# A change to a kernel

A Trainium2 kernel in Tile. Each change is traced through the code before it is run; then its result is given, and at the end why.

## The inputs

From the reference program:

~~~python
D_MODEL = 1024
BATCH = 1
SEQ = 1024
DEPTH = 1
DEC_BATCH = 1
DEC_SEQ = 256
PAST_LEN = 128
GRID_W = 64
NA_HEADS = 8
NA_HEAD_DIM = 64
NA_WIDTH = NA_HEADS * NA_HEAD_DIM
NA_WIN_ROWS = 8
NA_WIN_COLS = 16
RW_HEADS = 8
RW_HEAD_DIM = 64
RW_WIDTH = RW_HEADS * RW_HEAD_DIM
DECAY_LORA = 64
AAA_LORA = 64
GATE_LORA = 160
MEM_TOKENS = 256
MEM_HEADS = 4
MEM_HEAD_DIM = 128
MEM_WIDTH = MEM_HEADS * MEM_HEAD_DIM
BRANCH_WIDTH = 512
N_BRANCH = 3
D_FF = 2816
RMS_EPS = 1e-6
GN_EPS = 64e-5
RW_COLS = 3 * RW_WIDTH + 2 * DECAY_LORA + 2 * AAA_LORA + GATE_LORA
IN_COLS = 3 * NA_WIDTH + RW_COLS + MEM_WIDTH + N_BRANCH * D_MODEL
kernel_name = 'hybrid_natten_rwkv7_memory_encoder'
~~~

The reference program's inputs, by name, type and shape:

~~~text
x_prompt: float32 [1, 1024, 1024]
x_sample: float32 [1, 256, 1024]
mem_prompt: float32 [1, 256, 1024]
mem_sample: float32 [1, 256, 1024]
attn_norm: float32 [1, 1024]
w_in: float32 [1, 1024, 7072]
na_rpb: float32 [1, 8, 15, 31]
rw_conv: float32 [1, 3, 1952]
rw_decay0: float32 [1, 2, 512]
rw_decay2: float32 [1, 2, 64, 512]
rw_a0: float32 [1, 2, 512]
rw_a2: float32 [1, 2, 64, 512]
rw_g2: float32 [1, 160, 512]
rw_k_k: float32 [1, 512]
rw_k_a: float32 [1, 512]
rw_r_k: float32 [1, 8, 64]
rw_lnx_w: float32 [1, 512]
rw_lnx_b: float32 [1, 512]
mem_norm: float32 [1, 1024]
w_mem_kv: float32 [1, 1024, 1024]
w_branch: float32 [1, 3, 512, 1024]
w_out: float32 [1, 1024, 1024]
ffn_norm: float32 [1, 1024]
w_up: float32 [1, 1024, 5632]
ffn_conv: float32 [1, 3, 5632]
ffn_conv_b: float32 [1, 5632]
w_down: float32 [1, 2816, 1024]
final_norm: float32 [1024]
~~~

## The kernel

This version passes the check below. Parts that the changes do not touch are left out, as marked.

~~~python
import numpy as np
from contextlib import ExitStack, contextmanager, nullcontext
from itertools import chain
import concourse.bass as bass
import concourse.tile as tile
from concourse import mybir
F32 = mybir.dt.float32
F32R = mybir.dt.float32r
F16 = mybir.dt.float16
AF = mybir.ActivationFunctionType
ALU = mybir.AluOpType
AX = mybir.AxisListType
PSUM = bass.MemoryType.PSUM
# ... lines 14 to 57 left out
CONV_IDX = {n: i for i, n in enumerate(sorted(CONV_COL, key=lambda n: BLK[n]))}
def make_consts():
    c = {}
    c["ident"] = np.eye(128, dtype=np.float32)
# ... lines 62 to 73 left out
        same = (j[:, None] // (2 * b)) == (j[None, :] // (2 * b))
# ... lines 75 to 92 left out
def lay_out(a):
# ... lines 94 to 114 left out
    o["rw_decay2"] = f(a["rw_decay2"][0].reshape(128, 512))
    o["rw_a2"] = f(a["rw_a2"][0].reshape(128, 512))
# ... lines 117 to 126 left out
class Builder:
    def __init__(self, tc, ins, outs):
        self.tc, self.nc, self.ins, self.outs = tc, tc.nc, ins, outs
    def load_consts(self, ctx):
        nc, a = self.nc, self.ins
        self.cp = cp = ctx.enter_context(self.pool("consts"))
        def ld(name, shape, dt=F32, eng=None):
            t = cp.tile(shape, dt, name="c_" + name)
            (eng or nc.sync).dma_start(t, a[name])
            return t
        self.ident = ld("ident", [128, 128])
        self.attn_norm = ld("attn_norm", [128, 8])
        self.mem_norm = ld("mem_norm", [128, 8])
        self.ffn_norm = ld("ffn_norm", [128, 8])
# ... lines 141 to 144 left out
    def split(self, hi, lo, src, eng=None):
        nc = self.nc
        nc.scalar.copy(hi, src)
        (eng or nc.vector).tensor_sub(lo, src, hi.bitcast(F32))
    def weight_block(self, src, kt=8):
# ... lines 150 to 152 left out
        for k in range(0, kt, 4):
            raw = self.rawp.tile([128, 4, 128], F32, tag="wraw", name="wraw", bufs=self.rawn)
            nc.sync.dma_start(raw, src[:, k:k + 4])
            self.split(hi[:, k:k + 4], lo[:, k:k + 4], raw)
        return hi, lo
    def dense_steps(self, src, xhi, xlo, evac, kt=8, tok=TOK):
        nc = self.nc
        whi, wlo = self.weight_block(src, kt)
# ... lines 161 to 205 left out
    def transpose_split(self, xs, gain, hi, lo, c0, psp, tag):
        nc = self.nc
        n = 128 * len(xs)
        for k in range(8):
            ps = psp.tile([128, 512], F32, tag=tag, name="ps_" + tag)
            for i, x in enumerate(xs):
                nc.tensor.transpose(ps[:, 128 * i:128 * i + 128], x[:, 128 * k:128 * k + 128], self.ident)
            h, l = hi[k][:, c0:c0 + n], lo[k][:, c0:c0 + n]
            nc.scalar.activation(h, ps[:, :n], AF.Copy, scale=gain[:, k:k + 1])
            nc.vector.scalar_tensor_tensor(l, in0=ps[:, :n], scalar=gain[:, k:k + 1], in1=h.bitcast(F32),
                                           op0=ALU.mult, op1=ALU.subtract)
    def norm_T(self, rows, gain, hi, lo, pool, psp, first=False):
        nc = self.nc
        for g in range(0, len(rows), 4):
            xs = []
            for r in rows[g:g + 4]:
                x = pool.tile([128, D], F32, tag="nx", name="nx", bufs=6)
                with self.tc.high_priority() if first else nullcontext():
                    nc.sync.dma_start(x, r)
                rs = self.rms_rows(pool, x, "n")
                nc.gpsimd.tensor_scalar(x, x, scalar1=rs, scalar2=1.0, op0=ALU.mult, op1=ALU.mult)
                xs.append(x)
            self.transpose_split(xs, gain, hi, lo, 128 * g, psp, "d")
            yield
    def raw_pool(self, ctx, name, bufs):
        self.rawp, self.rawn = ctx.enter_context(self.pool("raw" + name)), bufs
    def pool(self, name, bufs=1, **kw):
        return self.tc.tile_pool(name=name, bufs=bufs, reuse_waits="tile", **kw)
    def build(self):
        nc, tc, a = self.nc, self.tc, self.ins
        self.x_rows = [a["x_prompt"][128 * i:128 * i + 128] for i in range(8)] + \
                      [a["x_sample"][128 * i:128 * i + 128] for i in range(2)]
        with ExitStack() as ctx:
            self.load_consts(ctx)
            self.dr = ctx.enter_context(tc.tile_pool(name="dram", bufs=1, space=DRAM))
            self.H = ctx.enter_context(self.pool("hT", side="right")).tile([128, 16 * T], F32R, name="hT")
            wx = ExitStack()
            self.wp = wx.enter_context(self.pool("wp", 2, side="right"))
            self.GT = [self.dr.tile([128, T], F32, name="GT%d" % i) for i in range(24)]
            bx = ExitStack()
            self.bp = bx.enter_context(self.pool("bonus"))
            self.hhi, self.hlo = [[self.H[:, T * k:T * k + T] for k in range(i, i + 8)] for i in (0, 8)]
            self.st = bx.enter_context(self.pool("nap"))
            self.raw_pool(bx, "r", 2)
            raws = self.rawp, self.rawn
            with ExitStack() as cx:
                self.rc = cx.enter_context(self.pool("rc"))
                with self.pool("ps1", 4, space=PSUM) as self.psd, ExitStack() as rx:
                    self.raw_pool(rx, "p", 6)
                    self.part_mem_project()
                    self.part_rw_project()
                self.rawp, self.rawn = raws
                self.psd = bx.enter_context(self.pool("ps2", 2, space=PSUM))
                self.part_rwkv()
            self.part_attention()
            bx.close()
            mx = ExitStack()
            first = self.part_merge(mx)
            self.X2 = [self.dr.tile([128, D], F32, name="X2_%d" % i) for i in range(10)]
            self.AD = [[self.dr.tile([128, 5, n, 128], F32, name="AD%d_%d" % (u, f)) for f, n in F_GROUPS] for u in range(2)]
            ux = ExitStack()
            self.xk = ux.enter_context(self.pool("xk"))
            (_, n0), (_, n1) = PARTS
            self.X0, x1 = [self.xk.tile([128, 8 * n0], F32, tag="xk%d" % i, name="xk%d" % i) for i in range(2)]
            self.X2K = self.xk.tile([128, 16 * n1], F32, name="xk2")
            rows = lambda x, n: x.rearrange("p (k w) -> p k w", k=8)
            self.xz = [[rows(self.X0, n0), rows(x1, n0)], [rows(self.X2K[:, 8 * n1 * u:8 * n1 * u + 8 * n1], n1) for u in range(2)]]
            self.raw_pool(ux, "w", 5)
            with wx, mx:
                self.part_out(first)
            h2 = ctx.enter_context(self.pool("h2", side="right"))
            self.H2 = h2.tile([128, 15360], F32R, name="h2T")
            self.fw = [h2.tile([128, 2, 512], F32R, name="fw0")]
            self.part_ffn(ux)
    def merged(self, part, k, t0, n):
        u, r = divmod(t0, 640)
        z = r >= PARTS[1][0]
        t, w = PARTS[z]
        c = 32 * t + (8 * part + k) * 2 * w + u * w + r - t
        return self.H[:, c:c + n]
    def rwkv_consts(self):
        nc, a, rc = self.nc, self.ins, self.rc
        def ld(name, shape, dt=F32):
            t = rc.tile(shape, dt, name="c_" + name)
            nc.sync.dma_start(t, a[name])
            return t
# ... lines 292 to 299 stand in the diff
        self.ident16 = ld("ident16", [128, 128], F16)
        d0 = ld("rw_decay0", [128, 2, 4])
        a0 = ld("rw_a0", [128, 2, 4])
        ka = ld("rw_k_a", [128, 4])
        self.d0h = rc.tile([128, 2, 4], F32, name="d0h")
        nc.vector.tensor_scalar_mul(self.d0h, d0, 0.5)
        self.a0h = rc.tile([128, 2, 4], F32, name="a0h")
        nc.vector.tensor_scalar_mul(self.a0h, a0, 0.5)
        self.kah = rc.tile([128, 4], F32, name="kah")
        nc.vector.tensor_scalar_mul(self.kah, ka, 0.5)
        self.kao = rc.tile([128, 4], F32, name="kao")
        nc.vector.tensor_scalar(self.kao, ka, scalar1=-0.5, scalar2=1.0, op0=ALU.mult, op1=ALU.add)
        dr = self.dr
        self.RKV = [[dr.tile([128, 4, 256], F32, name="RKV%d_%d" % (p, s)) for s in range(5)] for p in range(4)]
        self.VR = [dr.tile([128, 20, 2, 64], F32, name="VR%d" % p) for p in range(4)]
        self.Y = [[dr.tile([128, 20, 64], F32, name="Y%d_%d" % (d, p)) for p in range(4)] for d in range(2)]
        self.bonus = self.bp.tile([128, 2, 4, 10, 2], F32, name="bonus")
        rk = ld("rw_r_k", [128, 4])
        self.rk = rc.tile([128, 4, 2], F32, name="rk2")
        nc.vector.tensor_mul(self.rk, self.headones[:, 0::64].unsqueeze(1).broadcast_to((128, 4, 2)),
                             rk.unsqueeze(2).broadcast_to((128, 4, 2)))
        self.LW = [dr.tile([128, 2, 256], F32, name="LW%d" % s) for s in range(5)]
        self.G = [dr.tile([128, T], F32, name="G%d" % p) for p in range(4)]
    def part_rw_project(self):
        nc, tc, a = self.nc, self.tc, self.ins
        with self.pool("rwp", 2) as pool, self.pool("psn", 2, space=PSUM) as pss, self.pool("psv", 2, space=PSUM) as psv:
            sel = pool.tile([20, 10, 128], F32, name="sel", bufs=1)
            nc.sync.dma_start(sel, a["sel"])
            zb = [pool.tile([128, TPAD], F32, name="zb%d" % i, bufs=1) for i in range(2)]
            for z in zb:
                for c in (0, TP + 1, TP + 2, TPAD - 1):
                    nc.gpsimd.memset(z[:, c:c + 1], 0.0)
            vst = [pool.tile([128, 4, 2, 64], F32, name="vst%d" % i, bufs=1) for i in range(4)]
            for v in vst:
                nc.gpsimd.memset(v, 0.0)
            nv = 0
            g2 = pool.tile([128, 512], F32, name="g2", bufs=1)
            nc.sync.dma_start(g2, a["rw_g2"][0:128])
            g2t = pool.tile([128, 512], F32, name="g2t", bufs=1)
            nc.sync.dma_start(g2t[96:128], a["rw_g2"][128:160])
            count = [0]
            def conv(name, out):
                z = zb[count[0] % 2]
                count[0] += 1
                def evac(ps, t0, n):
                    nc.scalar.copy(z[:, pcol(t0):pcol(t0) + n], ps)
                self.dense(a["w_in"][BLK[name]], self.hhi, self.hlo, evac)
                w = self.rw_conv[:, CONV_IDX[name], :]
                m = TPAD - 2
                nc.scalar.activation(out[:, 1:1 + m], z[:, 1:1 + m], AF.Copy, scale=w[:, 1:2])
                nc.vector.scalar_tensor_tensor(out[:, 1:1 + m], in0=z[:, 0:m], scalar=w[:, 0:1],
                                               in1=out[:, 1:1 + m], op0=ALU.mult, op1=ALU.add)
                nc.vector.scalar_tensor_tensor(out[:, 1:1 + m], in0=z[:, 2:2 + m], scalar=w[:, 2:3],
                                               in1=out[:, 1:1 + m], op0=ALU.mult, op1=ALU.add)
            inner = slice(1, TPAD - 1)
            cv = lambda n: pool.tile([128, TPAD], F32, tag="cv", name="cv" + n, bufs=7)
            xw = cv("xw")
            conv("xw", xw)
            nc.scalar.activation(xw[:, inner], xw[:, inner], AF.Tanh)
            xa = cv("xa")
            conv("xa", xa)
            for s in range(5):
                c = pcol(256 * s)
                nc.sync.dma_start(self.LW[s][:, 0], xw[:, c:c + 256])
                nc.sync.dma_start(self.LW[s][:, 1], xa[:, c:c + 256])
            xg = cv("xg")
            conv("xg", xg)
            nc.scalar.activation(xg[:, inner], xg[:, inner], AF.Tanh, scale=0.5)
            nc.gpsimd.tensor_scalar(xg[:, inner], xg[:, inner], scalar1=0.5, scalar2=0.5, op0=ALU.mult, op1=ALU.add)
            xt = cv("xt")
            conv("xt", xt)
            nc.scalar.activation(xt[96:128, inner], xt[96:128, inner], AF.Tanh, scale=0.5)
            nc.gpsimd.tensor_scalar(xt[96:128, inner], xt[96:128, inner], scalar1=0.5, scalar2=0.5, op0=ALU.mult,
                                    op1=ALU.add)
            for p in range(4):
                for t0, n in TOK:
                    ps = pss.tile([128, 512], F32, tag="s", name="ps_g")
                    c = pcol(t0)
                    nc.tensor.matmul(ps[:, :n], lhsT=g2[:, 128 * p:128 * p + 128], rhs=xg[:, c:c + n],
                                     start=True, stop=False)
                    nc.tensor.matmul(ps[:, :n], lhsT=g2t[96:128, 128 * p:128 * p + 128], rhs=xt[96:128, c:c + n],
                                     start=False, stop=True)
                    gs = pool.tile([128, 512], F32, tag="gs", name="gs", bufs=2)
                    nc.vector.tensor_copy(gs[:, :n], ps[:, :n])
                    nc.sync.dma_start(self.G[p][:, t0:t0 + n], gs[:, :n])
            for p in range(4):
                r, k, v, kk, sq = (cv(n) for n in ("r", "k", "v", "kk", "sq"))
                conv("k%d" % p, k)
                nc.vector.tensor_scalar_mul(kk[:, inner], k[:, inner], self.k_k[:, p:p + 1])
                nc.scalar.activation(sq[:, inner], kk[:, inner], AF.Square)
                pq = pss.tile([128, 512], F32, tag="s", name="ps_ss")
                for j in range(10):
                    c = pcol(128 * j)
                    nc.tensor.matmul(pq[:, 2 * j:2 * j + 2], lhsT=sq[:, c:c + 128], rhs=self.headones[:, 0::64],
                                     start=True, stop=True)
                small = lambda n: pool.tile([128, 20], F32, tag=n, name=n, bufs=2)
                m, rt, rs = small("km"), small("kq"), small("kr")
                nc.vector.tensor_scalar_max(m, pq[:, 0:20], 1e-24)
                nc.scalar.activation(rt, m, AF.Sqrt)
                nc.vector.reciprocal(rs, rt)
                self.rsqrt_step(rs, m, pool, "k", [128, 20])
                conv("v%d" % p, v)
                pr = pss.tile([128, 512], F32, tag="s", name="ps_rs")
                nc.tensor.transpose(pr[0:20, 0:128], rs, self.ident)
                rr = pool.tile([32, 128], F32, tag="krr", name="krr", bufs=2)
                nc.scalar.activation(rr[0:20], pr[0:20, 0:128], AF.Copy, scale=-1.0)
                for t0, n in TOK:
                    pb = pss.tile([128, 512], F32, tag="s", name="ps_kb")
                    for j in range(n // 128):
                        nc.tensor.matmul(pb[:, 128 * j:128 * j + 128], lhsT=sel[:, t0 // 128 + j, :], rhs=rr[0:20],
                                         start=True, stop=True)
                    c = pcol(t0)
                    nc.vector.tensor_mul(kk[:, c:c + n], kk[:, c:c + n], pb[:, :n])
                conv("r%d" % p, r)
                for s in range(5):
                    c = pcol(256 * s)
                    for i, x in enumerate((kk, r, k, v)):
                        nc.sync.dma_start(self.RKV[p][s][:, i, :], x[:, c:c + 256])
                    ps = psv.tile([128, 512], F32, tag="v", name="ps_vt")
                    for j in range(4):
                        nc.tensor.transpose(ps[0:64, 128 * j:128 * j + 128], v[:, c + 64 * j:c + 64 * j + 64],
                                            self.ident)
                    vt = vst[nv % 4]
                    nv += 1
                    pv = ps[0:64].rearrange("p (j h i) -> p j h i", j=4, h=2)
                    nc.scalar.copy(vt[64:128, :, 0, :], pv[:, :, 0, :])
                    nc.vector.tensor_copy(vt[0:64, :, 1, :], pv[:, :, 1, :])
                    nc.sync.dma_start(self.VR[p][:, 4 * s:4 * s + 4], vt)
    def part_rwkv(self):
# ... lines 429 to 436 stand in the diff
            self.LT = [pool.tile([128, 4, 128], F32, name="LT_%d" % i, bufs=1) for i in range(2)]
            for t in self.L1 + self.LT:
                nc.gpsimd.memset(t, 0.0)
            self.item_no = 0
            fwd = [0, 1, 2, 3, 4]
            bwd = [3, 2, 1, 0, 4]
            work = []
            for p in range(4):
                for i in range(5):
                    work.append((p, 0, fwd[i]))
                    work.append((p, 1, bwd[i]))
            state = {}
            prev = None
            self.filler = chain(self.na_steps(), self.gate_steps(self.st, range(RWKV_GATES + ATTENTION_GATES)))
            self.owed, self.filled = 0.0, 0
            steps = 9.0 * (16 + RWKV_GATES) / len(work)
            for w in work:
                it = self.rw_prepare(pool, *w)
                self.fill(steps * FILL_PREPARE)
                if prev is not None:
                    self.rw_chain(pool, prev, state)
                self.fill(steps * (FILL_ALL - FILL_PREPARE))
                prev = it
            self.rw_chain(pool, prev, state)
    def rw_prepare(self, pool, p, d, s):
        nc = self.nc
        i = self.item_no
        self.item_no += 1
        L1, LT = self.L1[i % 3], self.LT[i % 2]
        tl = lambda shape, tag, dt=F32, bufs=2: pool.tile(shape, dt, tag=tag, name=tag, bufs=bufs)
        pc = slice(128 * p, 128 * p + 128)
        dl = slice(64 * d, 64 * d + 64)
        kr = tl([128, 3, 256], "kr")
# ... lines 470 to 482 stand in the diff
        sg = th[:, 0]
        nc.gpsimd.tensor_scalar(sg, sg, scalar1=1.0, scalar2=1.0, op0=ALU.mult, op1=ALU.add)
        cc = tl([128, 2, 256], "cc", bufs=1)
        if d == 0:
            nc.vector.tensor_tensor_scan(cc[:, 1], data0=self.reset, data1=sg, initial=0.0,
                                         op0=ALU.mult, op1=ALU.add)
        else:
            nc.vector.tensor_tensor_scan(cc[:, 1, ::-1], data0=self.reset, data1=sg[:, ::-1],
                                         initial=0.0, op0=ALU.mult, op1=ALU.add)
        nc.gpsimd.tensor_sub(cc[:, 0], cc[:, 1], sg)
        E2 = tl([128, 4, 64], "E2", bufs=1)
        nc.scalar.activation(E2, cc[:, 1].rearrange("p (c s) -> p c s", c=4), AF.Exp, scale=KAPPA)
        nc.scalar.activation(cc, cc, AF.Exp, scale=-KAPPA)
        E01 = cc.rearrange("p x (c s) -> p c x s", c=4)
        end = 63 if d == 0 else 0
        wC = tl([128, 4], "wC", bufs=4)
        nc.gpsimd.tensor_copy(wC, E01[:, :, 1, end])
        krc = kr.rearrange("p x (c s) -> p c x s", c=4)
        nc.vector.tensor_mul(L1[0:64, :, 0, :].rearrange("p c (x s) -> p c x s", x=2), E01[0:64], krc[0:64, :, 0:2, :])
        nc.vector.tensor_mul(L1[64:128, :, 1, :].rearrange("p c (x s) -> p c x s", x=2)[:, :, ::-1, :], E01[64:128],
                             krc[64:128, :, 0:2, :])
        b = tl([128, 4, 64], "b", bufs=1)
        bf = b.rearrange("p c s -> p (c s)")
        nc.gpsimd.tensor_scalar(bf, th[:, 1], scalar1=-0.5, scalar2=-0.5, op0=ALU.mult, op1=ALU.add)
        nc.gpsimd.tensor_mul(bf, bf, kr[:, 0])
        kd = tl([128, 256], "kd", bufs=1)
        nc.gpsimd.tensor_scalar(kd, th[:, 1], scalar1=self.kah[:, p:p + 1], scalar2=self.kao[:, p:p + 1],
                                op0=ALU.mult, op1=ALU.add)
        nc.vector.tensor_mul(kd, kd, kr[:, 2])
        rb = tl([128, 256], "rb", bufs=1)
        nc.gpsimd.tensor_mul(rb, kd, kr[:, 1])
        BK = tl([128, 4, 3, 64], "BK", bufs=1)
        bb = lambda t: t.unsqueeze(2).broadcast_to((128, 4, 2, 64))
        nc.vector.tensor_mul(BK[:, :, 0::2, :], bb(b), bb(E2))
        nc.vector.tensor_mul(BK[:, :, 1, :], kd.rearrange("p (c s) -> p c s", c=4), E2)
# ... lines 518 to 523 stand in the diff
            nc.tensor.matmul(gE[:, 128 * c:128 * c + 128], lhsT=BK[0:64, c, 0:2, :].rearrange("p x s -> p (x s)"),
                             rhs=L1[0:64, c, 0, :], start=True, stop=True)
        for c in range(4):
            nc.tensor.matmul(gO[:, 128 * c:128 * c + 128], lhsT=BK[64:128, c, 1:3, :].rearrange("p x s -> p (x s)"),
                             rhs=L1[64:128, c, 1, :], start=True, stop=True)
        gE = gE.rearrange("p (c x t) -> p c x t", c=4, x=2)
# ... lines 530 to 552 stand in the diff
        nc.scalar.copy(f(Lh), f(LT))
        Ll = tl([128, 4, 128], "Ll", F16, bufs=2)
        nc.gpsimd.tensor_sub(f(Ll), f(LT), f(Lh))
        XT = tl([128, 4, 128], "XT%d" % (i % 2), F16, bufs=2)
        nc.vector.tensor_mul(XT, Lh, bc(self.lev[:, d, 0, :]))
        nc.vector.tensor_add(XT, XT, bc(self.ident16))
        X = tl([128, 4, 128], "X%d" % (i % 2), F16, bufs=2)
        nc.vector.transpose(f(X), f(XT))
        for l in range(1, 6):
            Lk = tl([128, 4, 128], "Lk%d" % (i % 2), F16, bufs=1)
            nc.gpsimd.tensor_mul(Lk, Lh, bc(self.lev[:, d, l, :]))
            py = self.psi.tile([128, 4, 128], F32, tag="i%d" % (i % 2), name="ps_y")
            for c in range(4):
                nc.tensor.matmul(py[:, c, :], lhsT=Lk[:, c, :], rhs=X[:, c, :], start=True, stop=True)
            Yl = tl([128, 4, 128], "Yl%d" % (i % 2), F16, bufs=1)
            nc.scalar.copy(Yl, py)
            px = self.psi.tile([128, 4, 128], F32, tag="i%d" % (i % 2), name="ps_x")
            for c in range(4):
                nc.tensor.matmul(px[:, c, :], lhsT=XT[:, c, :], rhs=Yl[:, c, :], start=True, stop=True)
            X2 = tl([128, 4, 128], "X%d" % (i % 2), F16, bufs=2)
            nc.scalar.copy(f(X2), f(px))
            nc.vector.tensor_add(f(X2), f(X), f(X2))
            XT2 = tl([128, 4, 128], "XT%d" % (i % 2), F16, bufs=2)
            if l < 5:
                nc.vector.transpose(f(XT2), f(X2))
            else:
                pt = self.psi.tile([128, 4, 128], F16, tag="i%d" % (i % 2), name="ps_xt")
                for c in range(4):
                    nc.tensor.transpose(pt[:, c, :], X2[:, c, :], self.ident16)
                nc.scalar.copy(f(XT2), f(pt))
            X, XT = X2, XT2
        IX = tl([128, 4, 128], "IX", F16, bufs=1)
        nc.vector.tensor_sub(IX, bc(self.ident16), X)
        pe = self.psi.tile([128, 4, 128], F32, tag="i%d" % (i % 2), name="ps_e")
        for c in range(4):
            nc.tensor.matmul(pe[:, c, :], lhsT=Lh[:, c, :], rhs=X[:, c, :], start=True, stop=False)
            nc.tensor.matmul(pe[:, c, :], lhsT=Ll[:, c, :], rhs=X[:, c, :], start=False, stop=True)
        Er = IX
        nc.vector.tensor_add(f(Er), f(IX), f(pe))
        pe = self.psi.tile([128, 4, 128], F32, tag="i%d" % (i % 2), name="ps_n")
        for c in range(4):
            nc.tensor.matmul(pe[:, c, :], lhsT=Er[:, c, :], rhs=XT[:, c, :], start=True, stop=True)
        TT = tl([128, 4, 128], "TT", bufs=2)
        nc.vector.tensor_add(f(TT), f(XT), f(pe))
        return dict(p=p, d=d, s=s, L1=L1, L3=L3, TT=TT, R=R, wC=wC)
    def rw_chain(self, pool, it, state):
        nc = self.nc
        p, d, s = it["p"], it["d"], it["s"]
        L1, L3, TT, R, wC = (it[n] for n in ("L1", "L3", "TT", "R", "wC"))
        order = range(4) if d == 0 else range(3, -1, -1)
        first = s == 4 or (s == 0 if d == 0 else s == 3)
        last = s == 4 or (s == 3 if d == 0 else s == 0)
        Ys = pool.tile([128, 4, 64], F32, tag="Ys", name="Ys", bufs=2)
        order = list(order)
        for n, c in enumerate(order):
            if n == 0:
                if first:
                    nc.gpsimd.memset(R[0:64, c, 0, :], 0.0)
                    nc.gpsimd.memset(R[64:128, c, 1, :], 0.0)
                else:
                    S = state.pop((p, d))
                    nc.scalar.copy(R[0:64, c, 0, :], S[0:64])
                    nc.vector.tensor_copy(R[64:128, c, 1, :], S[64:128])
            ps = self.psc.tile([128, 3, 2, 64], F32, tag="c", name="ps_c")
            for h in range(2):
                nc.tensor.matmul(ps[:, 0, h, :], lhsT=L1[:, c, h, :], rhs=R[:, c, h, :], start=True, stop=True)
            Q = pool.tile([128, 2, 64], F32, tag="Q", name="Q", bufs=4)
            nc.scalar.copy(Q, ps[:, 0])
            nc.tensor.matmul(ps[:, 1].rearrange("p h i -> p (h i)"), lhsT=TT[:, c, :],
                             rhs=Q.rearrange("p h i -> p (h i)"), start=True, stop=True)
            more = n < 3 or not last
            if more:
                SW = pool.tile([128, 64], F32, tag="SW", name="SW", bufs=2)
                nc.gpsimd.tensor_scalar(SW[0:64], R[0:64, c, 0, :], scalar1=wC[0:64, c:c + 1], scalar2=1.0,
                                        op0=ALU.mult, op1=ALU.mult)
                nc.gpsimd.tensor_scalar(SW[64:128], R[64:128, c, 1, :], scalar1=wC[64:128, c:c + 1], scalar2=1.0,
                                        op0=ALU.mult, op1=ALU.mult)
            nc.scalar.copy(R[0:64, c, 0, :], ps[0:64, 1, 0, :])
            nc.vector.tensor_copy(R[64:128, c, 1, :], ps[64:128, 1, 1, :])
            for h in range(2):
                nc.tensor.matmul(ps[:, 2, h, :], lhsT=L3[:, c, h, :], rhs=R[:, c, h, :], start=True, stop=True)
# ... lines 634 to 646 left out
    def part_mem_project(self):
# ... lines 648 to 651 left out
        with self.pool("mp") as pool:
# ... lines 653 to 662 left out
            def values(h):
                def evac(ps, t0, n):
                    v = pool.tile([128, 512], F32, tag="mh", name="mv", bufs=2)
                    nc.scalar.copy(v, ps)
# ... lines 667 to 669 left out
            with self.pool("pn") as pn, self.pool("psA", 4, space=PSUM) as psp:
# ... lines 671 to 679 left out
    def token_major(self, dst, src, n):
        nc = self.nc
        for j in range(0, n // 128, 4):
            m = min(4, n // 128 - j)
            pt = self.pst.tile([128, 4, 128], F32, tag="t", name="ps_tm")
            for i in range(m):
                nc.tensor.transpose(pt[:, i], src[:, 128 * (j + i):128 * (j + i) + 128], self.ident)
            nc.scalar.copy(dst[:, j:j + m], pt[:, :m])
    def na_steps(self):
# ... lines 689 to 703 left out
        def value_out(dst):
            def evac(ps, t0, n):
                v = pool.tile([128, 512], F32, tag="s0", name="sv", bufs=2)
                nc.scalar.copy(v[:, :n], ps)
# ... lines 708 to 724 left out
    def part_attention(self):
# ... lines 726 to 732 left out
        with ExitStack() as cx:
            pool = cx.enter_context(self.pool("at", 2))
            self.pss = cx.enter_context(self.pool("pss", 2, space=PSUM))
            self.pso = cx.enter_context(self.pool("pso", 1, space=PSUM))
            self.pst = cx.enter_context(self.pool("pst", 1, space=PSUM))
# ... lines 738 to 750 left out
    def transpose_rows(self, P, n, pt, half, PT):
        nc = self.nc
        nb = min(n, 512) // 128
        for i in range(nb):
            nc.tensor.transpose(pt[:, i, :], P[:, 128 * i:128 * i + 128], self.ident)
        if n > 512:
            nc.tensor.transpose(half, P[:, 512:576], self.ident)
        h = nb // 2
        nc.scalar.copy(PT[:, :h], pt[:, :h])
        nc.vector.tensor_copy(PT[:, h:nb], pt[:, h:nb])
        if n > 512:
            nc.scalar.copy(PT[0:64, 4], half)
    def store_split(self, pool, ps, n, dst, c0, hi_from=None):
# ... lines 764 to 769 left out
    def grid_attention(self, pool, hp):
        nc, a = self.nc, self.ins
        ld = lambda dst, src: nc.sync.dma_start(dst.bitcast(F32), src)
        vf = pool.tile([128, T], F32R, tag="Q", name="vf", bufs=3)
        ld(vf, self.NV[hp])
# ... lines 775 to 777 left out
        for e in range(2):
# ... lines 779 to 782 left out
            ld(Q[0:64], self.NQ[hp][0][f])
            ld(Q[64:128], self.NQ[hp][1][f])
            ld(K[0:64], self.NK[hp][0][f])
            ld(K[64:128], self.NK[hp][0][f])
            ld(KL[0:64], self.NK[hp][1][f])
            ld(KL[64:128], self.NK[hp][1][f])
            tb = pool.tile([128, 14, 64], F32, tag="tb", name="tb", bufs=2)
            rp = self.RP[2 * hp + e]
            for u in range(2):
                src = bass.AP(rp.tensor, rp.offset + (1 - u) * 64 * 128 + 63, [[127, 64], [64 * 128, 14], [1, 64]])
                nc.sync.dma_start(tb[64 * u:64 * u + 64], src)
# ... lines 794 to 798 left out
            for tiles in (range(0, 4), range(4, 8), range(8, 10)):
                po = self.pso.tile([128, 512], F32, tag="o", name="ps_o")
                for qt in tiles:
# ... lines 802 to 826 left out
                    pt = self.pst.tile([128, 4, 128], F32, tag="t", name="ps_pt")
                    self.transpose_rows(P, n, pt, po[0:64, 256 + 128 * (qt % 2):384 + 128 * (qt % 2)], PT)
# ... lines 829 to 835 left out
                if e == 1:
                    n = 128 * len(tiles)
                    ot = self.pso.tile([128, 512], F32, tag="o", name="ps_ot")
                    for i, qt in enumerate(tiles):
                        nc.tensor.transpose(ot[:, 128 * i:128 * i + 128], O[:, qt].rearrange("p e f -> p (e f)"),
                                            self.ident)
                    self.store_split(pool, ot[:, :n], n, self.O[0][hp], 128 * tiles[0])
    def memory_attention(self, pool, h):
        nc = self.nc
        scale = 128 ** -0.5
        ld = lambda dst, src: nc.sync.dma_start(dst.bitcast(F32), src)
        vf = pool.tile([128, T], F32R, tag="Q", name="mvf", bufs=3)
        ld(vf[:, :512], self.MV[h])
# ... lines 849 to 852 left out
        for i in range(2):
            ld(q[i], self.MQ[h][i])
            ld(k[i], self.MK[h][i])
        for tiles in (range(0, 4), range(4, 8), range(8, 10)):
            s = tiles[0] // 8
            po = self.pso.tile([128, 512], F32, tag="o", name="ps_mo")
            for qt in tiles[::2]:
                ps = self.pss.tile([128, 2, 512], F32, tag="s", name="ps_ms")
                ks = slice(256 * s, 256 * s + 256)
                for u in range(2):
                    qs = slice(128 * (qt + u), 128 * (qt + u) + 128)
                    for n, (i, j) in enumerate(((0, 0), (1, 0), (0, 1))):
# ... lines 865 to 875 left out
                pt = self.pst.tile([128, 2, 256], F32, tag="t", name="ps_mt")
                PT = pool.tile([128, 2, 256], F32, tag="PT", name="mPT", bufs=2)
                for u in range(2):
                    for j in range(2):
                        nc.tensor.transpose(pt[:, j, 128 * u:128 * u + 128], P[:, u, 128 * j:128 * j + 128], self.ident)
                nc.scalar.copy(PT[:, 0], pt[:, 0])
                nc.vector.tensor_copy(PT[:, 1], pt[:, 1])
# ... lines 883 to 888 left out
    def rw_finish_consts(self, pool):
# ... lines 890 to 894 left out
        nc.vector.tensor_add(self.bonus[:, 0], self.bonus[:, 0], self.bonus[:, 1])
        for h in range(2):
            o = slice(64 - 64 * h, 128 - 64 * h)
            nc.sync.dma_start(self.f_w[o], a["rw_lnx_w"][h].unsqueeze(0).broadcast_to((64, 4, 64)))
            for u in range(2):
                nc.vector.tensor_copy(self.f_bonus[o, :, :, u], self.bonus[64 * u:64 * u + 64, 0, :, :, h])
    def rw_norm(self, pool, p):
        nc = self.nc
        tl = lambda shape, tag: pool.tile(shape, F32, tag=tag, name=tag, bufs=1)
        y, y1, v = tl([128, 20, 64], "y"), tl([128, 20, 64], "y1"), tl([128, 20, 64], "yv")
# ... lines 905 to 912 left out
        mu = tl([128, 20], "mu")
# ... lines 914 to 917 left out
        m = tl([128, 20], "m")
        nc.vector.tensor_reduce(m, y1, axis=AX.X, op=ALU.add)
        nc.vector.tensor_scalar(m, m, scalar1=1.0 / 64, scalar2=GN_EPS, op0=ALU.mult, op1=ALU.add)
        rt, rs = tl([128, 20], "rt"), tl([128, 20], "rs")
# ... lines 922 to 927 left out
        g = tl([128, T], "y1")
        nc.sync.dma_start(g, self.G[p])
        return y, g
    def rw_finish(self, pool, p, y, g):
        nc = self.nc
        for t0, n in TOK:
            pt = self.pst.tile([128, 512], F32, tag="t", name="ps_yt")
            for c in range(n // 64):
                for h in range(2):
                    i = slice(64 - 64 * h, 128 - 64 * h)
                    nc.tensor.matmul(pt[64 * h:64 * h + 64, 64 * c:64 * c + 64], lhsT=y[i, t0 // 64 + c, :],
                                     rhs=self.ident[i, i], start=True, stop=True)
            o = pool.tile([128, 512], F32, tag="fo", name="fo", bufs=1)
            nc.vector.scalar_tensor_tensor(o[:, :n], in0=pt[:, :n], scalar=self.f_b[:, p:p + 1], in1=g[:, t0:t0 + n],
                                           op0=ALU.add, op1=ALU.mult)
            self.store_split(pool, o[:, :n], n, self.O[1][p], t0)
    def part_merge(self, mx):
        nc, a, dr = self.nc, self.ins, self.dr
        with self.pool("mg") as pool, self.pool("psm", 6, space=PSUM) as self.psd, ExitStack() as rx:
# ... lines 947 to 980 left out
            for i, (n, m) in enumerate(order):
# ... lines 982 to 989 left out
        self.wo = mx.enter_context(self.pool("wo", side="right"))
# ... lines 991 to 1000 left out
    def part_out(self, first):
        nc, a, pool = self.nc, self.ins, self.wo
        with self.pool("pso2", 2, space=PSUM) as psp, self.pool("psx", 2, space=PSUM) as pst, ExitStack() as rx:
            tmp = rx.enter_context(self.pool("ot"))
# ... lines 1005 to 1007 left out
            for z, (t, w) in enumerate(PARTS):
# ... lines 1009 to 1011 left out
            def turn(i, x, junk):
# ... lines 1013 to 1016 left out
                for k in range(8):
                    nc.tensor.transpose(ps[:, k], xn[:, 128 * k:128 * k + 128], self.ident)
# ... lines 1019 to 1023 left out
            def products(tiles):
                ps = {i: psp.tile([128, 1024], F32, tag="w", name="ps_w") for i in tiles}
                for k in range(8):
                    for i in tiles:
                        wh, wl = ws[k]
                        for n, (l, r) in enumerate(((0, wh), (1, wh), (0, wl))):
# ... lines 1030 to 1035 left out
            for n, i in enumerate(OUT_ORDER):
# ... lines 1037 to 1086 left out
    def part_ffn(self, ux):
        nc, a = self.nc, self.ins
        with ExitStack() as px:
            self.psd = px.enter_context(self.pool("psf", 8, space=PSUM))
            self.fp = pool = ux.enter_context(self.pool("ff"))
# ... lines 1092 to 1166 left out
    def ffn_up(self):
# ... lines 1168 to 1176 left out
        def out(f, j, c, ps):
# ... lines 1178 to 1180 left out
            if j == 0:
                nc.scalar.copy(p1, ps)
# ... lines 1183 to 1293 left out
        def first():
# ... lines 1295 to 1303 left out
            for n, (j, c) in enumerate(FIRST):
# ... lines 1305 to 1360 left out
    def ffn_down(self, ux, act_step, down):
# ... lines 1362 to 1364 left out
        ps, x2, y, late = {}, {}, {}, []
        with ExitStack() as cx:
            def buffers():
                ux.close()
                pool = self.fd = cx.enter_context(self.pool("fd"))
# ... lines 1370 to 1450 left out
            for k, (n, f0, f1) in enumerate(segs):
# ... lines 1452 to 1454 left out
                for f in range(f0, f1):
                    g, i = divmod(f, 11)
                    hi, lo = [x[:, 128 * i:128 * i + 128] for x in self.aset[t % 2][g]]
                    for m, (u, v) in enumerate(((hi, 0), (lo, 0), (hi, 1))):
# ... lines 1459 to 1470 left out
_INS = ["x_prompt", "x_sample", "mem_prompt", "mem_sample", "attn_norm", "w_in", "na_rpb", "rw_conv", "rw_decay0",
        "rw_decay2", "rw_a0", "rw_a2", "rw_g2", "rw_k_k", "rw_k_a", "rw_r_k", "rw_lnx_w", "rw_lnx_b", "mem_norm",
        "w_mem_kv", "w_branch", "w_out", "ffn_norm", "w_up", "ffn_conv", "ffn_conv_b", "w_down", "final_norm"]
_OUTS = [((1024, 1024), "float32"), ((256, 1024), "float32")]
def kernel(**inputs):
# ... lines 1476 to 1481 left out
    for name, v in laid.items():
        arrays["in_" + name] = v
        ins[name] = nc.dram_tensor("in_" + name, v.shape, mybir.dt.from_np(v.dtype), kind="ExternalInput").ap()
    for i, (shape, dtype) in enumerate(_OUTS):
# ... lines 1486 to 1491 left out
~~~

## The check

Each version is built for the chip and then run in the instruction-level simulator with its race detector on. The run must end, and the outputs must be finite and agree with the reference within bounds. A version can fail by a data race, a semaphore race, a deadlock, NaN or inf, wrong values, a read of memory that it has not written, or a refusal by the build. The simulator fills memory that was never written with NaN and refuses most reads of bytes that still belong to an earlier tile. Tile gives a tile its slot at its first write; tiles of one tag take their slots in the order in which the code first writes them, while other ready work may be reordered; a deadlock over slots is found when the kernel is built.

## Change 1, to the kernel above

~~~diff
--- before.py
+++ after.py
@@ -292,8 +292,11 @@
         self.rw_conv = ld("rw_conv", [128, 16, 3])
         self.headones = ld("headones", [128, 128])
         self.k_k = ld("rw_k_k", [128, 4])
-        self.decay2 = ld("rw_decay2", [128, 512])
-        self.a2 = ld("rw_a2", [128, 512])
+        self.low2 = rc.tile([128, 2, 2, 512], F32, name="low2")
+        nc.gpsimd.memset(self.low2, 0.0)
+        for d in range(2):
+            for x, w in enumerate((a["rw_decay2"], a["rw_a2"])):
+                nc.sync.dma_start(self.low2[64 * x:64 * x + 64, d, x], w[64 * d:64 * d + 64])
         self.tri = ld("tri", [128, 2, 2, 64])
         self.lev = ld("lev", [128, 2, 6, 128], F16)
         self.reset = ld("reset", [128, 256])
@@ -429,8 +432,7 @@
         nc, tc = self.nc, self.tc
         with ExitStack() as cx:
             pool = cx.enter_context(self.pool("rw", 2))
-            self.psg = cx.enter_context(self.pool("psg", 2, space=PSUM))
-            self.psl = cx.enter_context(self.pool("psl", 1, space=PSUM))
+            self.psg = cx.enter_context(self.pool("psg", 3, space=PSUM))
             self.psi = cx.enter_context(self.pool("psi", 1, space=PSUM))
             self.psc = cx.enter_context(self.pool("psc", 1, space=PSUM))
             self.L1 = [pool.tile([128, 4, 2, 128], F32, name="L1_%d" % i, bufs=1) for i in range(3)]
@@ -470,13 +472,12 @@
         nc.sync.dma_start(kr, self.RKV[p][s][:, 0:3, :])
         R = tl([128, 4, 2, 64], "R", bufs=3)
         nc.sync.dma_start(R, self.VR[p][:, 4 * s:4 * s + 4])
-        if d == 0:
-            self.lw = tl([128, 2, 256], "lw", bufs=1)
-        lw = self.lw
-        nc.sync.dma_start(lw[dl], self.LW[s][dl])
-        ps = self.psl.tile([128, 512], F32, tag="l", name="ps_l")
-        nc.tensor.matmul(ps[:, 0:256], lhsT=self.decay2[dl, pc], rhs=lw[dl, 0], start=True, stop=True)
-        nc.tensor.matmul(ps[:, 256:512], lhsT=self.a2[dl, pc], rhs=lw[dl, 1], start=True, stop=True)
+        lw = tl([128, 256], "lw")
+        for x in range(2):
+            nc.sync.dma_start(lw[64 * x:64 * x + 64], self.LW[s][dl, x])
+        ps = self.psg.tile([128, 512], F32, tag="g", name="ps_l")
+        for x in range(2):
+            nc.tensor.matmul(ps[:, 256 * x:256 * x + 256], lhsT=self.low2[:, d, x, pc], rhs=lw, start=True, stop=True)
         th = tl([128, 2, 256], "th", bufs=1)
         nc.scalar.activation(th[:, 0], ps[:, 0:256], AF.Tanh, bias=self.d0h[:, d, p:p + 1], scale=0.5)
         nc.scalar.activation(th[:, 1], ps[:, 256:512], AF.Tanh, bias=self.a0h[:, d, p:p + 1], scale=0.5)
@@ -518,6 +519,17 @@
         BD = tl([128, 4, 3, 64], "BD", bufs=1)
         nc.gpsimd.tensor_mul(BD.rearrange("p c x s -> p c (x s)"), BK.rearrange("p c x s -> p c (x s)"),
                              wC.unsqueeze(2).broadcast_to((128, 4, 192)))
+        L3 = tl([128, 4, 2, 128], "L3", bufs=3)
+        pt = self.psg.tile([128, 512], F32, tag="g", name="ps_bo")
+        for j in range(2):
+            nc.tensor.matmul(pt[:, 2 * j:2 * j + 2], lhsT=rb[:, 128 * j:128 * j + 128], rhs=self.rk[:, p, :],
+                             start=True, stop=True)
+        nc.scalar.copy(self.bonus[:, d, p, 2 * s:2 * s + 2, :], pt[:, 0:4].rearrange("p (j h) -> p j h", j=2))
+        pt = self.psg.tile([128, 2, 4, 64], F32, tag="g", name="ps_bt")
+        for h in range(2):
+            for c in range(4):
+                src = BD[64 * h:64 * h + 64, c, h:h + 2, :].rearrange("p x s -> p (x s)")
+                nc.tensor.transpose(pt[:, h, c], src, self.ident[64 * h:64 * h + 64, 64 * h:64 * h + 64])
         gE = self.psg.tile([128, 512], F32, tag="g", name="ps_gE")
         gO = self.psg.tile([128, 512], F32, tag="g", name="ps_gO")
         for c in range(4):
@@ -530,23 +542,14 @@
         gO = gO.rearrange("p (c x t) -> p c x t", c=4, x=2)
         strict = lambda lo, hi: self.tri[lo:hi, d, 0, :].unsqueeze(1).broadcast_to((hi - lo, 4, 64))
         incl = self.tri[:, d, 1, :].unsqueeze(1).broadcast_to((128, 4, 64))
-        L3 = tl([128, 4, 2, 128], "L3", bufs=3)
+        for h in range(2):
+            nc.scalar.copy(L3[:, :, h, 64 * h:64 * h + 64], pt[:, h])
         nc.vector.tensor_mul(LT[0:64, :, 0:64], gE[0:64, :, 0, :], strict(0, 64))
         nc.vector.tensor_mul(LT[64:128, :, 64:128], gO[64:128, :, 1, :], strict(64, 128))
         nc.vector.tensor_mul(L1[64:128, :, 0, 0:64], gE[64:128, :, 0, :], strict(64, 128))
         nc.vector.tensor_mul(L1[0:64, :, 1, 64:128], gO[0:64, :, 1, :], strict(0, 64))
         nc.vector.tensor_mul(L3[:, :, 0, 64:128], gE[:, :, 1, :], incl)
         nc.vector.tensor_mul(L3[:, :, 1, 0:64], gO[:, :, 0, :], incl)
-        for h in range(2):
-            pt = self.psg.tile([128, 512], F32, tag="g", name="ps_bt")
-            for c in range(4):
-                src = BD[64 * h:64 * h + 64, c, h:h + 2, :].rearrange("p x s -> p (x s)")
-                nc.tensor.transpose(pt[:, 64 * c:64 * c + 64], src, self.ident[64 * h:64 * h + 64, 64 * h:64 * h + 64])
-            nc.scalar.copy(L3[:, :, h, 64 * h:64 * h + 64], pt[:, 0:256].rearrange("p (c j) -> p c j", c=4))
-        for j in range(2):
-            nc.tensor.matmul(pt[:, 256 + 2 * j:258 + 2 * j], lhsT=rb[:, 128 * j:128 * j + 128], rhs=self.rk[:, p, :],
-                             start=True, stop=True)
-        nc.scalar.copy(self.bonus[:, d, p, 2 * s:2 * s + 2, :], pt[:, 256:260].rearrange("p (j h) -> p j h", j=2))
         f = lambda t: t.rearrange("p c t -> p (c t)")
         bc = lambda m: m.unsqueeze(1).broadcast_to((128, 4, 128))
         Lh = tl([128, 4, 128], "Lh", F16)
~~~

### Trace

1. The diff, hunk by hunk.
- Hunk 1: `decay2` and `a2` give way to `low2` [128, 2, 2, 512] fp32 in pool `rc`, one GpSimd memset and four DMAs into it.
- Hunk 2: pool `psl` is removed; `psg` goes from 2 to 3 bufs, tag "g".
- Hunk 3: `lw` becomes [128, 256], bufs 2, filled by two DMAs per item; `ps_l` moves to tag "g"; both matmuls contract over 128 partitions.
- Hunk 4: `L3` is declared earlier; new tile `ps_bo` for the bonus matmuls; one tile `ps_bt` [128, 2, 4, 64] takes all eight transposes, ahead of `gE` and `gO`.
- Hunk 5: the two ScalarE copies into `L3` move ahead of the VectorE masks; the old per-h `ps_bt` block and old bonus block are removed.

2. `low2` writers. The memset covers all of it. The DMAs `self.low2[64 * x:64 * x + 64, d, x]` write, for x=0, partitions 0..63 of [d, 0] with decay rows 64d..64d+63; for x=1, partitions 64..127 of [d, 1] with a2 rows 64d..64d+63. Shapes are [64, 512] on both sides. The DMAs overwrite memset bytes in one tile, a write-after-write that Tile tracks by tile access history. The other halves stay 0.0, so no NaN enters the contraction.

3. `lw` values. `self.LW[s][:, 0]` holds `xw`, `[:, 1]` holds `xa`. For d=1, `dl` is 64:128: `lw[0:64]` gets xw rows 64..127, `lw[64:128]` gets xa rows 64..127. Both halves are written on every item before `rhs=lw` is read. Matmul x=0: `low2[:, d, 0, pc]` has decay in rows 0..63 and zeros below, giving decay2[dl]ᵀ·xw[dl] in columns 0:256. Matmul x=1: zeros above, a2 in rows 64..127, giving a2[dl]ᵀ·xa[dl] in columns 256:512. These equal the old products, and the two Tanh reads keep their columns. Operands are fp32 SBUF from partition 0, K=128, N=256, legal for one bank. Both carry `start=True, stop=True`, so the second clear touches bits only and nothing accumulates afterwards.

4. Space. SBUF: `low2` is 2·2·512·4 = 8192 bytes per partition against 2·2048 = 4096 removed, growth 4096 bytes. `lw` was 2048 bytes × 1 and is 1024 × 2, unchanged. The other pools open at that time are partly left out, so no total can be formed. PSUM in `part_rwkv`: before, `ps2` 2 + `psg` 2 + `psl` 1 + `psi` 2 tags + `psc` 1 = 8 banks, counting one tag in `ps2`; after, 2 + 3 + 2 + 1 = 8. `ps_bt` is 2·4·64·4 = 2048 bytes, exactly one bank, the size of the tag already.

5. Slots of tag "g". Order of first writes per item: `ps_l`, `ps_bo`, `ps_bt`, `gE`, `gO`, five tiles over three slots. Can a tile wait for a slot whose release needs that tile?
- `ps_l` is released by the two Tanh reads, which need only `ps_l`.
- `ps_bo` needs `rb`, which follows from `th`; its release is the bonus copy, which needs nothing later.
- `ps_bt` is released by the two copies into `L3`; `gE` and `gO` by the six VectorE multiplies. At most `ps_bt`, `gE`, `gO` are live together, which is three.
- Item 0: slots a, b, c go to `ps_l`, `ps_bo`, `ps_bt`; `gE` reuses a after the Tanh reads, `gO` reuses b after the bonus copy. Item 1's `ps_l` takes c after the `L3` copies. Item 39 behaves alike.
- The `L3` copies need an `L3` slot: bufs 3, the holder three items back was consumed by its `rw_chain`, traced two items earlier. The count of live tiles never passes the bufs, so no cycle forms.

6. Bonus block. `pt[:, 2 * j:2 * j + 2]` for j=0,1 writes columns 0..3; the copy reads `pt[:, 0:4]` as (j h) into `bonus[:, d, p, 2s:2s+2, :]`. Same mapping as the old columns 256..259. Both matmuls use all 128 rows of the array and share one row tile. In the old code they sat in the h=1 `ps_bt` bank next to transposes from partitions 64..127; that pairing was a full-array write after a half-array write, and it is gone.

7. The transposes. `src = BD[64 * h:64 * h + 64, c, h:h + 2, :]` is [64, 128]; the output `pt[:, h, c]` is [128, 64] fp32.
- h=0, c=0..3: operands in partitions 0..63, `ident[0:64, 0:64]`, output columns 0..255.
- h=1, c=0..3: operands in partitions 64..127, `ident[64:128, 64:128]`, output columns 256..511.
The Trainium skill, "TensorE: Matmul & The Clock Gate", states that the row tile position follows the start partition of the operands, and that matmuls in distinct row groups run concurrently. So h=0 runs on array rows 0..63 and h=1 on rows 64..127, two different row tiles of one tiling mode. Both write all 128 PSUM partitions, every quadrant of the same bank.

8. Does anything order (h=0, c=3) against (h=1, c=0)? They are neighbours on the TensorE queue. They write disjoint columns, so no data dependency joins them. Both read `BD`, written by one `nc.gpsimd.tensor_mul`, so both become ready at the same moment. The old code had `pt = self.psg.tile(...)` inside `for h in range(2)`: each row tile had its own tile, and two live tiles never share a bank. That allocation was removed with the block, and the new one stands outside the h loop. The copy `nc.scalar.copy(L3[...], pt[:, h])` for h=0 is now traced after all eight transposes, so no other engine's access sits between the two groups to force a wait. Tile gives two TensorE instructions queue order only. The Trainium skill, "PSUM — Partial Sum Buffer", states that different row tiles may not access one bank at the same time, that software must synchronise them, and that such writes raise the collision error at four or more fp32 columns. Each write here has 64 columns. In-order start and end does not exclude overlap in time. This is an unguarded bank conflict, first met at item 0 (p=0, d=0, s=0).

9. Remaining places. `gE` (rows 0..63) and `gO` (rows 64..127) are separate live tiles, hence separate banks. The last transpose (h=1) is followed by `gE` from the other row tile, in a different slot while `ps_bt` is live. The two `L3` copies are both on ScalarE and read `pt[:, h]` as [128, 4, 64], element (c, j) matching the old rearrange; they write columns 64h..64h+63, disjoint from the VectorE writes at `[0, 64:128]` and `[1, 0:64]`, so `L3` is fully covered.

10. Weighing. Values, initialisation, PSUM count and slot order all close. The SBUF growth of 4096 bytes cannot be summed and would surface at build if it overflowed; nothing printed shows that. The one fault traced is two row tiles writing the single bank of `ps_bt` with queue order alone, present on every item. The forecast is that the build succeeds and the race detector reports a PSUM bank conflict at the first item's transposes.

Verdict before the run: it fails with a data race (chance of passing: 14 in 100).

### Result

The version failed with a data race.

~~~text
PsumBankConflict: PSUM bank conflict (core 0): PE WRITE(ps_bt_3073) and the earlier PE WRITE(ps_bt_3073) both use PSUM bank 3, partitions 0-31, and nothing orders them: the earlier instruction is PE instruction #1748 and engine PE is only synchronized with PE instructions through #1742. PSUM collision: two Tensor Engine matmuls from different row tiles (stationary operands at SBUF partitions 0 and 64, tiling mode 64x128) write the same PSUM bank quadrant (partitions 0-127 and 0-127) without ordering. The PE array runs different row tiles of one tiling mode concurrently; on trn2 this is NRT error 1004 (PSUM_COLLISION) at 4 or more fp32 columns per matmul and silently wrong sums at 1-2 columns.
Prior Instruction I-3077 :  PE Matmult out=[dt.float32@ps_bt_3073_set+192:[[512, 128], [1, 64]]] in=[dt.float32@c_ident_58_set:[[128, 64], [1, 64]], dt.float32@BD_3066_set+576:[[768, 64], [1, 128]]] start_tensor_calc=True stop_tensor_calc=True is_transpose=True tile_size=(64, 128) tile_position=(0, 0) 
Current Instruction I-3078 :  PE Matmult out=[dt.float32@ps_bt_3073_set+256:[[512, 128], [1, 64]]] in=[dt.float32@c_ident_58_set+8256:[[128, 64], [1, 64]], dt.float32@BD_3066_set+49216:[[768, 64], [1, 128]]] start_tensor_calc=True stop_tensor_calc=True is_transpose=True tile_size=(64, 128) tile_position=(64, 0) 
~~~

## Trying a fix

Step 8 found this fault: I-3077 is the h=0, c=3 transpose, output offset 192, tile position (0, 0); I-3078 is h=1, c=0, offset 256, position (64, 0); both write `ps_bt_3073` in bank 3. Sharing one bank requires one row tile for all eight.

~~~diff
--- before.py
+++ after.py
@@ -529,6 +529,6 @@
         for h in range(2):
             for c in range(4):
-                src = BD[64 * h:64 * h + 64, c, h:h + 2, :].rearrange("p x s -> p (x s)")
-                nc.tensor.transpose(pt[:, h, c], src, self.ident[64 * h:64 * h + 64, 64 * h:64 * h + 64])
+                src = BD[:, c, h:h + 2, :].rearrange("p x s -> p (x s)")
+                nc.tensor.matmul(pt[:, h, c], lhsT=src, rhs=self.ident[:, 64 * h:64 * h + 64], start=True, stop=True)
         gE = self.psg.tile([128, 512], F32, tag="g", name="ps_gE")
         gO = self.psg.tile([128, 512], F32, tag="g", name="ps_gO")
~~~

All eight products now use 128 partitions, so `ps_bt` sees one row tile. Columns 64h..64h+63 of `ident` select the same rows of `BD`; the other rows add finite values times zero. Tiles, banks and slots stay as they were: five tiles over three slots, no new SBUF. The remaining risks are fp32 matmul rounding in place of a pass-through transpose, and a later fault that the first one hid; both look small. Chance of passing: 86 in 100.

The patched version passed the check.

The run confirms that the patched lines pass; the patched version was not run on a chip. The patch cures the fault: all eight products use one row tile. It gives up the pass-through transposes for fp32 matmuls and any overlap of the two row groups. "Sharing one bank requires one row tile for all eight" is false: a wait between the two groups would also let them share the bank.

## Why change 1 failed

The deciding rule stands in the message and, in agreement, in the Trainium skill, "PSUM — Partial Sum Buffer": different row tiles may not access one bank at once, and software must synchronise them. Before the change `ps_bt` was allocated inside the `h` loop, so each row tile had its own tile, and two live tiles never share a bank. By that page a chip would be harmed too, with error 1004 at 4 or more columns and 64 written here (not run on a chip).

The trace in hindsight. Step 8 decided it: it named the pair (h=0, c=3) and (h=1, c=0). The remark in step 6, "a full-array write after a half-array write", holds in traced order: the old bonus matmuls follow the h=1 transposes in the same tile, with the `L3` copy of that tile between them. The build went through, which settles the SBUF growth of 4096 bytes and the slot order of tag "g". Step 4's count of 8 banks assumed one tag in `ps2`, whose users are left out. The first run stopped before the values were compared; the patched version's outputs agreed with the reference within the bounds.

To carry over. When matmuls or transposes from different row tiles of one tiling mode come to write the same PSUM bank and quadrant, as here after a tile allocation was hoisted out of a loop, check that more than TensorE queue order stands between them; disjoint columns do not protect them.
